# A change to a kernel

A Trainium2 kernel in Tile. Each change is traced through the code before it is run; then its result is given, and at the end why.

## The inputs

From the reference program:

~~~python
D_MODEL = 1024
BATCH = 1
SEQ = 1024
DEPTH = 1
EPS = 1e-6
GMLP_WIDTH = 768
GMLP_GROUPS = 4
GMLP_GROUP_DIM = GMLP_WIDTH // GMLP_GROUPS
GMLP_CHUNK = 128
HEAD_DIM = 64
HEADS_PER_GROUP = 4
DILATED_GROUPS = ((128, 1), (512, 4), (2048, 16))
N_ATTN_GROUPS = 3
N_ATTN_HEADS = N_ATTN_GROUPS * HEADS_PER_GROUP
ATTN_WIDTH = N_ATTN_HEADS * HEAD_DIM
ATTN_OUT_WIDTH = HEADS_PER_GROUP * HEAD_DIM
ATTN_BLOCK = 128
ROPE_THETA = 500000.0
ROT_DIM = HEAD_DIM // 4
N_BRANCHES = 2
IN_WIDTH = 2 * GMLP_WIDTH + 3 * ATTN_WIDTH + N_BRANCHES * D_MODEL
D_FF = 2816
CONV_WIDTH = 3
kernel_name = "hybrid_gmlp_dilated_attn_convffn"
_drawn_inputs = setup_inputs
def setup_inputs(seed: int = 0) -> dict:
    key = jax.random.key(seed)
    ks = jax.random.split(key, 16)
    f32 = jnp.float32
    nrm = lambda k, shape, scale: jax.random.normal(k, shape, f32) * scale
    return {
        "x": nrm(ks[0], (BATCH, SEQ, D_MODEL), 1.0),
        "positions": jnp.broadcast_to(jnp.arange(SEQ, dtype=jnp.int32), (BATCH, SEQ)),
        "mix_norm_g": 1.0 + nrm(ks[1], (DEPTH, D_MODEL), 0.02),
        "w_in": nrm(ks[2], (DEPTH, D_MODEL, IN_WIDTH), D_MODEL ** -0.5),
        "gmlp_norm_g": 1.0 + nrm(ks[3], (DEPTH, GMLP_WIDTH), 0.02),
        "w_spatial": nrm(ks[4], (DEPTH, GMLP_GROUPS, GMLP_CHUNK, GMLP_CHUNK), GMLP_CHUNK ** -0.5),
        "b_spatial": 1.0 + nrm(ks[5], (DEPTH, GMLP_GROUPS, GMLP_CHUNK), 0.1),
        "w_branch_a": nrm(ks[6], (DEPTH, GMLP_WIDTH, D_MODEL), GMLP_WIDTH ** -0.5),
        "w_branch_b": nrm(ks[7], (DEPTH, ATTN_OUT_WIDTH, D_MODEL), ATTN_OUT_WIDTH ** -0.5),
        "w_out": nrm(ks[8], (DEPTH, D_MODEL, D_MODEL), D_MODEL ** -0.5),
        "ffn_norm_g": 1.0 + nrm(ks[9], (DEPTH, D_MODEL), 0.02),
        "w_up": nrm(ks[10], (DEPTH, D_MODEL, 2 * D_FF), D_MODEL ** -0.5),
        "conv_w": nrm(ks[11], (DEPTH, CONV_WIDTH, D_FF), CONV_WIDTH ** -0.5),
        "conv_b": nrm(ks[12], (DEPTH, D_FF), 0.01),
        "w_down": nrm(ks[13], (DEPTH, D_FF, D_MODEL), D_FF ** -0.5),
        "final_norm_g": 1.0 + nrm(ks[14], (D_MODEL,), 0.02),
    }
def setup_inputs(seed=0):
    import zlib
    import numpy as np
    out = dict(_drawn_inputs(seed))
    spreads = {}
    factors = {'mix_norm_g': 4.562,
     'gmlp_norm_g': 8.0,
     'ffn_norm_g': 11.238,
     'conv_b': 31.624,
     'final_norm_g': 8.244}
    for name, (base, spread) in spreads.items():
        noise = np.random.default_rng([zlib.crc32(name.encode()), seed]).standard_normal(out[name].shape)
        drawn = base * np.exp(spread * noise) if base else spread * noise
        out[name] = __import__('jax').numpy.asarray(drawn.astype(out[name].dtype))
    for name, factor in factors.items():
        out[name] = (out[name] * factor).astype(out[name].dtype)
    return out
~~~

## The kernel

This version passes the check below. Parts that the changes do not touch are left out, as marked.

~~~python
from contextlib import ExitStack
from fractions import Fraction
import numpy as np
import concourse.bass as bass
import concourse.tile as tile
from concourse import mybir
from concourse._compat import with_exitstack
from concourse.masks import make_identity
F32 = mybir.dt.float32
F32R = mybir.dt.float32r
BF16 = mybir.dt.bfloat16
I32 = mybir.dt.int32
AF = mybir.ActivationFunctionType
ALU = mybir.AluOpType
PSUM = bass.MemoryType.PSUM
DRAM = bass.MemoryType.DRAM
P = 128
S = 1024
D = 1024
NB = S // P
KT = D // P
HALF = 512
GW = 768
NCT = GW // P
NH = 4
HD = 64
DFF = 2816
NFF = DFF // P
EPS = 1e-6
NEG = -1.0e30
ROT = 16
# ... lines 32 to 38 stand in the diff
    pi = Fraction(
        31415926535897932384626433832795028841971693993751058209749445923078164062862, 10**76
    )
    rest = 1 / (2 * pi)
    parts = []
    for i in range(n):
        unit = Fraction(1, 2 ** (14 + 12 * i))
        c = (rest / unit).__floor__()
        parts.append(float(c * unit))
        rest -= c * unit
    return parts
def input_pairs():
    def by_dim(off, g, dims):
        return [off + 256 * g + 64 * h + d for d in dims for h in range(NH)]
# ... lines 53 to 55 left out
    for p in range(3):
        pairs.append(("zv", p))
# ... lines 58 to 65 left out
    for dt in (0, 1, 2, 3, "zu", 4, 5, 6, 7):
        if dt == "zu":
            for p in range(3):
                pairs.append(("zu", p))
                cols += run(OFF_U + 256 * p, 256)
        else:
            pairs.append(("ga", dt))
# ... lines 73 to 75 left out
def block_kernel(
    ctx: ExitStack,
# ... lines 78 to 93 left out
):
# ... lines 95 to 101 left out
    const = ctx.enter_context(tc.tile_pool(name="const", bufs=1))
    small = ctx.enter_context(tc.tile_pool(name="small", bufs=4))
    r_stack, g0_stack = ExitStack(), ExitStack()
    rpool = r_stack.enter_context(tc.tile_pool(name="rpool", bufs=1, side="right"))
    g0pool = g0_stack.enter_context(
        tc.tile_pool(name="g0pool", bufs=1, side="right", reuse_waits="tile")
    )
    ps_acc = ctx.enter_context(tc.tile_pool(name="ps_acc", bufs=3, space=PSUM))
    ps_tr = ctx.enter_context(tc.tile_pool(name="ps_tr", bufs=2, space=PSUM))
    dram = ctx.enter_context(tc.tile_pool(name="dram", bufs=1, space=DRAM))
# ... lines 112 to 114 left out
    ident = const.tile([P, P], F32, name="ident")
    mhalf = const.tile([P, 1], F32, name="mhalf")
    chan = const.tile([P, 8 + NCT + 4 * NFF + KT], F32, name="chan")
    lower, upper = slice(0, HALF), slice(HALF, D)
    QK = KT // 2
    NK = NFF // 2
# ... lines 121 to 126 left out
    def tr_tile(name):
        return ps_tr.tile([P, HALF], F32, name=name, tag="tr")
# ... lines 129 to 134 left out
    def to_parts(hi, lo, src, lo_eng):
        nc.scalar.activation(hi, src, AF.Copy)
        fn = lambda: lo_eng.tensor_tensor(lo, src, f32(hi), ALU.subtract)
        if written[0] and lo_eng is nc.vector:
            waiting.append(fn)
# ... lines 140 to 142 left out
        for _ in range(min(n, len(waiting))):
            waiting.pop(0)()
    def write_order():
        stack = ExitStack()
        stack.enter_context(
# ... lines 148 to 151 left out
    def end_order(stack):
        low(len(waiting))
        written[0] = False
        stack.close()
    def rms_scale(name, src, width, junk):
        ms = small.tile([P, 1], F32, name=f"ms_{name}", tag="ms")
        nc.scalar.activation(junk, src, AF.Square, accum_out=ms)
        me = small.tile([P, 1], F32, name=f"me_{name}", tag="me")
        nc.gpsimd.tensor_scalar(me, ms, 1.0 / width, EPS, ALU.mult, ALU.add)
        rs = small.tile([P, 1], F32, name=f"rs_{name}", tag="rs")
        nc.gpsimd.tensor_tensor(rs, me, mhalf, ALU.pow)
        return rs
    def load_broadcast(dst, src):
        nc.sync.dma_start(dst, src.partition_broadcast(P).rearrange("q o d -> q (o d)"))
    clock = [0]
    pending = {}
    def after(lag, fn, first=False):
        due = pending.setdefault(clock[0] + lag, [])
        due.insert(0 if first else len(due), fn)
# ... lines 171 to 177 left out
    pe_order = ExitStack()
    pe_order.enter_context(tc.manual_schedule(engines={mybir.EngineType.PE}))
# ... lines 180 to 187 left out
    PAIRS, _ = input_pairs()
    NP_IN = len(PAIRS)
    w_stack, c_in, cx_stack, x_stack = ExitStack(), ExitStack(), ExitStack(), ExitStack()
    yc = w_stack.enter_context(tc.tile_pool(name="yc", bufs=1))
    wt = w_stack.enter_context(tc.tile_pool(name="wt", bufs=5))
    cpool = c_in.enter_context(tc.tile_pool(name="cpool", bufs=1))
    cxp = cx_stack.enter_context(tc.tile_pool(name="cxp", bufs=1))
    xp = x_stack.enter_context(tc.tile_pool(name="xp", bufs=1))
    ps_d_stack = ExitStack()
    ps_d = ps_d_stack.enter_context(tc.tile_pool(name="ps_d0", bufs=3, space=PSUM))
    YC = yc.tile([P, 2, 1024], F32, name="YC")
    X = xp.tile([P, 8, 1024], F32, name="X")
    C = [cpool.tile([P, 2, 1024], F32, name=f"C{i}") for i in range(2)]
    C.append(cxp.tile([P, 2, 1024], F32, name="C2"))
# ... lines 202 to 208 left out
    def in_load(n, which):
        st = wt.tile([P, KT, P], F32, name=f"wr_{n}_{which}", tag="wr")
        nc.sync.dma_start(st, w_in[2 * n + which])
        raws[n, which] = st
    def weight_sums(st_a, st_v, t3s, key, name, t3_tile, sum_eng):
        if name == "P6":
            b11, b12, b22 = (flat(x) for x in (st_a[:, :QK], st_v[:, :QK], st_v[:, QK:]))
            t3s[key] = t3_tile()
            sum_eng.tensor_tensor(t3s[key], b22, b12, ALU.subtract)
            nc.vector.tensor_tensor(b12, b12, b11, ALU.subtract)
            nc.vector.tensor_tensor(b11, b22, b12, ALU.subtract)
        elif name == "P4":
            b21, t2 = flat(st_a[:, QK:]), flat(st_a[:, :QK])
            sum_eng.tensor_tensor(b21, b21, t2, ALU.subtract)
    def weight_src(st_a, st_v, t3s, key, name):
        if name == "P7":
            return t3s.pop(key).rearrange("p (k c) -> p k c", k=QK)
        st = st_a if name in ("P1", "P2", "P6", "P4") else st_v
        return st[:, QK:] if name in ("P2", "P4", "P3") else st[:, :QK]
# ... lines 228 to 237 left out
    def in_split(n, name):
# ... lines 239 to 243 left out
        return (
            lambda: nc.scalar.activation(op[:, 0], src, AF.Copy),
            lambda: nc.vector.tensor_tensor(op[:, 1], src, f32(op[:, 0]), ALU.subtract),
# ... lines 247 to 254 left out
    in_order = [(FIRST, name) for name in ("P1", "P2", "P6", "P7", "P5", "P4")]
    in_order += [(FIRST + 1, "P1"), (FIRST, "P3")]
    in_order += [(FIRST + 1, name) for name in ("P2", "P6", "P7", "P5", "P4", "P3")]
    for n in range(FIRST + 2, NP_IN):
        in_order += [(n, name) for name in ("P1", "P6", "P2", "P7", "P5", "P4", "P3")]
    in_ready = {"load": 0, "op": 0}
    def in_ahead(i, far, look):
        while in_ready["load"] < min(i + far, len(in_order)):
            n, name = in_order[in_ready["load"]]
            if name == "P1" or name == "P6":
                in_load(n, int(name == "P6"))
            in_ready["load"] += 1
# ... lines 267 to 272 left out
    swap0 = wt.tile([P, S], F32, name="ones", tag="swap", bufs=1)
# ... lines 274 to 279 left out
    rows_of = [
        [C[2][:, 0], C[2][:, 1], YC[:, 0], YC[:, 1]], [C[1 + b // 2][:, b % 2] for b in range(4)]
# ... lines 282 to 289 left out
    def load_lead(kt, cs=slice(0, HALF)):
        nc.sync.dma_start(lead_w[kt][:, cs], w_lead[kt, :, cs])
    load_lead(0, slice(0, 256))
    load_x(0, (0,))
    load_lead(0, slice(256, HALF))
    pos = lent[:, 11 * NB * (ROT // 2) :][:, 0:NB].bitcast(I32)
# ... lines 296 to 306 left out
    make_identity(nc, ident)
    warm = acc_tile("warm")
    def warm_up(n):
        for _ in range(n):
            nc.tensor.matmul(warm[:, :P], ident, ident, start=True, stop=True)
    mss, rss = {}, {}
    gate = small.tile([P, 1], F32, name="gate", tag="gate", bufs=1)
    def square_row(h, b):
        if b == 0:
            mss[h] = small.tile([P, 4], F32, name=f"ms_x{h}", tag="ms4", bufs=2)
# ... lines 317 to 319 left out
    def root(h):
        me = small.tile([P, 4], F32, name=f"me_x{h}", tag="me4", bufs=2)
        rs = rss[h] = small.tile([P, 4], F32, name=f"rs_x{h}", tag="rs4", bufs=2)
        for cs in (slice(0, 3), slice(3, 4)):
            n = cs.stop - cs.start
            nc.gpsimd.tensor_scalar(me[:, cs], mss[h][:, cs], 1.0 / D, EPS, ALU.mult, ALU.add)
            nc.gpsimd.tensor_tensor(rs[:, cs], me[:, cs], mhalf.to_broadcast([P, n]), ALU.pow)
    dgs = [YC[:, i, upper] for i in range(2)]
    def diagonal(h):
        for b in range(4):
            dg, rs = dgs[h][:, b * P : (b + 1) * P], rss[h][:, b : b + 1]
            nc.vector.tensor_scalar(dg, ident, rs, (-1.0, 1.0)[h], ALU.mult, ALU.mult)
    def spread(h):
        bc = tr_tile(f"rs_bc{h}")
# ... lines 334 to 344 left out
    def in_left(name, k):
# ... lines 346 to 351 left out
        if name in NEGATED:
            return (
                lambda: nc.scalar.activation(hi, src, AF.Copy, scale=-1.0),
                lambda: nc.vector.scalar_tensor_tensor(
                    lo, src, -1.0, f32(hi), ALU.mult, ALU.subtract
                ),
            )
        return (
            lambda: nc.scalar.activation(hi, src, AF.Copy),
            lambda: nc.vector.tensor_tensor(lo, src, f32(hi), ALU.subtract),
# ... lines 362 to 370 left out
    def raw_left(h, kt, n=2):
# ... lines 372 to 377 left out
        return (
            lambda: nc.scalar.activation(hi, xs, AF.Copy),
            lambda: nc.vector.tensor_tensor(lo, xs, f32(hi), ALU.subtract),
        )
    def scale_x(h, kt, bc):
        xs = x_half(kt, h)
        nc.vector.scalar_tensor_tensor(xs, xs, chan[:, kt : kt + 1], bc, ALU.mult, ALU.mult)
# ... lines 385 to 398 left out
    def c_half(n, i, h):
        kind, g = PAIRS[n]
# ... lines 401 to 406 left out
    def in_turn(n, ap):
        kind, g = PAIRS[n]
# ... lines 409 to 411 left out
    FUNC = {"zv": AF.Gelu, "zu": AF.Gelu}
    LEFT = {"P1": "A11", "P2": "A12", "P6": "S2", "P7": "S3", "P5": "S1", "P4": "A22", "P3": "S4"}
    SHARED = {"P2": "P1", "P4": "P7", "P3": "P5"}
    in_banks = {}
    held = []
    def in_product(n, name):
# ... lines 418 to 420 left out
        elif name == "P1" or n >= 3:
# ... lines 422 to 426 left out
        for i, (w, a, kt) in enumerate(HIGH_FIRST):
# ... lines 428 to 435 left out
        if (n, name) == (FIRST, "P4"):
            held.append(lambda: in_evict(n, name, acc))
# ... lines 438 to 441 left out
    def in_evict(n, name, acc):
        kind, _ = PAIRS[n]
        func = FUNC.get(kind, AF.Copy)
        src = in_turn(n, acc)
        c11, c12, c21, c22 = (c_half(n, i, h) for h in range(2) for i in range(2))
        add = nc.vector.tensor_tensor
        def final(i, h, t):
            if func != AF.Copy:
                nc.scalar.activation(t, t, func)
            in_final(n, i, h)
        if name == "P1":
            nc.scalar.activation(c12, src, AF.Copy)
        elif name == "P6":
            add(c12, c12, src, ALU.add)
        elif name == "P2":
# ... lines 457 to 460 left out
        elif name == "P5":
# ... lines 462 to 471 left out
    def lead_op(kt, a, cs=slice(0, HALF)):
        arena, row = LEAD_ROWS[kt // QK]
        return two(arena, row + kt % QK)[:, a, cs]
    def lead_parts(kt, cs=slice(0, HALF)):
        hi, lo, src = lead_op(kt, 0, cs), lead_op(kt, 1, cs), lead_w[kt][:, cs]
        gain = chan[:, kt : kt + 1]
        return (
            lambda: nc.scalar.activation(hi, src, AF.Copy, scale=gain),
            lambda: nc.vector.scalar_tensor_tensor(
                lo, src, gain, f32(hi), ALU.mult, ALU.subtract
            ),
        )
    def lead_pass(b, kt, p, cs=slice(0, HALF)):
# ... lines 485 to 497 left out
    def lead_step(blocks, kt, cs=slice(0, HALF)):
        for p in range(3):
            for b in blocks:
# ... lines 501 to 503 left out
    def lead_final(b):
        h, c = divmod(b, 4)
        nc.scalar.activation(
            lead_value(b), lead_banks[b], AF.Gelu, scale=rss[h][:, c : c + 1]
        )
    mixd = dram.tile([NCT, P, S], F32, name="mixd")
    gated = dram.tile([2, KT, P, S], F32, name="gated")
    qkd = {(g, o): dram.tile([256, S], F32, name=f"{o}d{g}") for g in GROUPS for o in "qk"}
    zv = {}
    def in_final(n, i, h):
        kind, p = PAIRS[n]
        ct = c_tile(n)
        hs = slice(h * HALF, (h + 1) * HALF)
        if kind == "zv":
            if (i, h) in ((0, 1), (1, 0)):
                for bb in range(2):
                    after(5 + bb if h else 4 + bb, lambda b=4 * h + 2 * bb: turn_v(ct, b))
            if (i, h) == (1, 0):
                for b in range(NB):
                    after(7 + 2 * b, lambda b=b: norm_v(b))
                    after(12 + 2 * b, lambda b=b: spatial(b))
# ... lines 525 to 529 left out
        elif kind == "qc":
            if (i, h) == (1, 0):
                for t, o in enumerate("qk"):
# ... lines 533 to 536 left out
        elif kind == "ga":
            nc.sync.dma_start(gated[i, p, :, hs], ct[:, i, hs])
        else:
            c = 2 * p + i
            ys = ya[:, c, hs]
            nc.vector.tensor_tensor(ys, ys, ct[:, i, hs], ALU.mult)
    def turn_v(ct, b):
        pt = tr_tile(f"vt_{b}")
        for k in range(4):
            o = (b + k // 2) * P
            nc.tensor.transpose(pt[:, k * P : (k + 1) * P], ct[:, k % 2, o : o + P], ident)
        nc.scalar.activation(
            zv["V"][:, b : b + 2], pt.rearrange("p (b c) -> p b c", b=2), AF.Copy
        )
    ms_lead = small.tile([P, NB], F32, name="ms_lead", tag="ms8", bufs=1)
    def square_lead(bs):
        junk = tr_tile(f"sq_{bs[0]}")
# ... lines 554 to 558 left out
        nc.gpsimd.tensor_scalar(ms, ms, 1.0 / GW, EPS, ALU.mult, ALU.add)
    def norm_v(b):
        v = zv["V"][:, b]
        ms = small.tile([P, 1], F32, name=f"ms_v{b}", tag="ms")
        nc.scalar.activation(zv["junk"], v, AF.Square, accum_out=ms)
        me = small.tile([P, 1], F32, name=f"me_v{b}", tag="me")
        nc.gpsimd.tensor_scalar(me, ms, 1.0 / GW, None, ALU.mult)
        nc.gpsimd.tensor_tensor(me, me, ms_lead[:, b : b + 1], ALU.add)
        rs = small.tile([P, 1], F32, name=f"rs_v{b}", tag="rs")
        nc.gpsimd.tensor_tensor(rs, me, mhalf, ALU.pow)
        def scale():
            for t in (lead_value(b), v):
                nc.vector.tensor_scalar(t, t, rs, None, ALU.mult)
        after(2, scale)
    def spatial(b):
# ... lines 574 to 578 left out
        def place(c):
            k, i = where[c]
            os = slice(i * P, (i + 1) * P)
            return vs[k][:, os], pm[k][:, os]
        for c in order:
            k = where[c][0]
            if k not in pm:
                pm[k] = tr_tile(f"pm_{b}_{k}")
            v, acc = place(c)
            if c % 3 == 1:
                for s in range(2):
                    hs = slice(s * 64, s * 64 + 64)
                    nc.tensor.matmul(
                        acc[hs], v[:, hs], wspT[:, (c * 2 + s) // 3, :], start=True, stop=True
# ... lines 593 to 595 left out
        for c in order:
            v, acc = place(c)
            nc.vector.scalar_tensor_tensor(
                v, acc, chan[:, 8 + c : 9 + c], b_bc[:, c, :], ALU.mult, ALU.add
# ... lines 600 to 606 left out
    def open_zv():
        zp = zv["pool"]
        zv["V"] = zp.tile([P, NB, 256], F32, name="V")
# ... lines 610 to 613 left out
        for c in range(2 * NCT):
            g = c * 64 // 192
            nc.sync.dma_start(
                b_bc[(c % 2) * 64 : (c % 2) * 64 + 64, c // 2, :],
                b_spatial[0, g : g + 1, :].partition_broadcast(64).rearrange("q o t -> q (o t)"),
# ... lines 619 to 631 left out
    def turned(n):
        sw = wt.tile([P, S], F32, name=f"swap_{n}", tag="swap", bufs=1)
        t = c_tile(n)[:, 0]
        for r in (0, 64):
            nc.sync.dma_start(sw[r : r + 64], t[64 - r : 128 - r])
        def rope():
            _, g = PAIRS[n]
            for h in range(2):
                def part(ap):
                    hs = slice(h * HALF, (h + 1) * HALF)
                    if not g:
                        return ap[:, hs]
                    r = 4 if g == 1 else 8
                    return ap.rearrange("p (r b j) -> p b r j", r=r, b=2)[:, h]
                cos, sin = (in_turn(n, YC[:, i, h * HALF : (h + 1) * HALF]) for i in range(2))
                nc.vector.tensor_tensor(part(sw), part(sw), sin, ALU.mult)
                nc.vector.tensor_tensor(part(t), part(t), cos, ALU.mult)
                nc.vector.tensor_tensor(part(t), part(t), part(sw), ALU.add)
# ... lines 650 to 664 stand in the diff
            if self.has_prev:
                self.halves = sorted((T - 1, T), key=lambda t: t % KSLOTS)
            self.parts = (0, 1) if self.has_prev else (1,)
            self.blocks = [(h, s) for h in range(NH) for s in self.parts]
            self.name = f"{g}_{T}"
# ... lines 670 to 676 stand in the diff
                    nc.sync.dma_start(t[half * 64 : half * 64 + 64], src)
                got.append(t)
            self.q_raw, self.k_raw = got
        def turn(self):
            qs = self.qs = at.tile([P, NH, P], F32R, name=f"qs_{self.name}", tag="qs", bufs=1)
            nc.scalar.activation(qs, self.q_raw, AF.Copy)
            nc.vector.tensor_tensor(
                qs[64:P], self.q_raw[64:P], f32(qs[64:P]), ALU.subtract
            )
            to_parts(kring[:, self.slot, 0], kring[:, self.slot, 1], self.k_raw, nc.vector)
        def score(self):
            name = self.name
            sc = ps_x.tile([P, 2, 2, 256], F32, name=f"sc_{name}", tag="sc")
            s0, s1 = (t % KSLOTS for t in self.halves)
            for h in range(NH):
                dst = sc[:, h % 2, h // 2, :]
                if self.has_prev:
                    for part in range(2):
                        keys = kring[:, s0 : s1 + 1 : s1 - s0, part, h, :]
                        nc.tensor.matmul(
                            dst, self.qs[:, h, :], keys, start=part == 0, stop=part == 1
                        )
# ... lines 699 to 707 stand in the diff
                o = 0 if self.halves[0] < self.T else P
                mk = mask[:, o : o + 256]
            else:
                mk = mask[:, P : 2 * P]
            if not self.has_prev:
                nc.vector.tensor_tensor(
                    pr_t[:, :, 0:P].rearrange("p (b a) t -> p a b t", a=2), sc[:, :, :, P:256],
                    mk.unsqueeze(1).unsqueeze(1).to_broadcast([P, 2, 2, P]), ALU.add,
                )
            for h in range(NH):
                nc.vector.tensor_tensor_reduce(
                    out=pr_t[:, h, lo:256],
                    in0=sc[:, h % 2, h // 2, 0 : 256 - lo],
                    in1=mk if self.has_prev else pr_t[:, h, 0:P],
                    op0=ALU.add,
                    op1=ALU.max,
                    scale=1.0,
# ... lines 725 to 739 stand in the diff
                pp = tr_tile(f"pp_{self.name}_{q}")
                for i, (h, s) in enumerate(self.blocks[q : q + 4]):
                    nc.tensor.transpose(
                        pp[:, i * P : (i + 1) * P], self.pr[:, h, s * P : (s + 1) * P], ident
                    )
                dst = pT[:, q : q + 4, :]
                src = pp.rearrange("p (i t) -> p i t", i=4)
                if q == 0:
                    nc.scalar.activation(dst, src, AF.Copy)
                else:
# ... lines 750 to 821 stand in the diff
            after(s + 13, self.product)
    def attention(g, ct):
        vts = {}
        def turn_v(T):
            pt = tr_tile(f"avt_{g}_{T}")
            for k in range(4):
                o = (T + k // 2) * P
                nc.tensor.transpose(pt[:, k * P : (k + 1) * P], ct[:, k % 2, o : o + P], ident)
            vt = at.tile([P, 2, 256], F32, name=f"v_{g}_{T}", tag="vt", bufs=4)
            nc.scalar.activation(vt, pt.rearrange("p (t c) -> p t c", t=2), AF.Copy)
# ... lines 832 to 846 stand in the diff
        nc.gpsimd.memset(sign[:, 1::2], -1.0)
        for m in (mask[:, 0:P], mask[:, 2 * P : 3 * P]):
            nc.gpsimd.affine_select(
                out=m, in_=m, compare_op=ALU.is_ge, fill=NEG,
                base=0, pattern=[[1, P]], channel_multiplier=-1,
            )
        def causal(m):
            nc.gpsimd.affine_select(
                out=m, in_=m, compare_op=ALU.is_ge, fill=NEG,
                base=0, pattern=[[-1, P]], channel_multiplier=1,
            )
        def parity_mask():
            pg = tr_tile("pg")
            nc.tensor.matmul(pg[:, :P], sign, sign, start=True, stop=True)
            nc.vector.tensor_scalar(mask2, pg[:, :P], 1.0, -0.5 * NEG, ALU.subtract, ALU.mult)
            causal(mask2)
        causal(mask[:, P : 2 * P])
        after(8, parity_mask)
    wsum = {n: dram.tile([NK, P, HALF], F32, name=f"w{n}") for n in ("T1", "T2", "T3", "T4")}
    wd_raw = {}
    wd = ya = None
    def w_quarter(j, k, kt):
        return w_down_t[:, j * NK + kt, k * HALF : (k + 1) * HALF]
    def wd_load(kt):
        if kt < NK:
            for j in range(2):
                for k in range(2):
                    t = wd.tile([P, HALF], F32, name=f"wd{j}{k}_{kt}", tag=f"wd{j}{k}")
                    nc.sync.dma_start(t, w_quarter(j, k, kt))
                    wd_raw[kt, j, k] = t
    def wd_sums(kt):
# ... lines 878 to 880 left out
        for dst, a, b, op in (
            (b22, b22, b12, ALU.subtract), (b12, b12, b11, ALU.subtract),
            (b11, b22, b11, ALU.add), (b21, b21, b11, ALU.subtract),
# ... lines 884 to 887 left out
    def y_parts(h):
        hs = slice(h * HALF, (h + 1) * HALF)
        for c in range(8):
            t = two(R, 8 * h + c)
            to_parts(t[:, 0], t[:, 1], ya[:, c, hs] if c < NCT else YC[:, c - NCT, hs], nc.vector)
    wstaged, wunits, gates, merged = {}, {}, {}, {}
    def load_b(dt):
        st, cs = wstaged[dt], slice(dt * P, (dt + 1) * P)
        nc.sync.dma_start(st[:, 0:6, :], wa_t[:, :, cs])
        nc.sync.dma_start(st[:, 6:8, :], wb_t[:, :, cs])
# ... lines 898 to 901 left out
    def prep_b(dt):
        if dt < KT:
            his, los = [], []
            for hf in range(2):
                if dt < 2:
                    i = counts["in_op"]
                    counts["in_op"] += 1
                    arena, row = G1, 4 + i % OPS_IN
                else:
                    arena, row = WB_ROWS[dt][hf]
                op = arena[:, row, :].rearrange("p (a k c) -> p a k c", a=2, k=QK)
                hi, lo = op[:, 0], op[:, 1]
                to_parts(hi, lo, wstaged[dt][:, hf * 4 : hf * 4 + 4, :], nc.vector if dt < 2 else nc.gpsimd)
# ... lines 915 to 921 stand in the diff
    def rot_bank(name):
        if not rot_halves:
            t = ps_x.tile([P, 2, HALF], F32, name=name, tag="sc")
            rot_halves.extend((t[:, 1], t[:, 0]))
        return rot_halves.pop()
    def beginning():
        nc.scalar.dma_start(chan, per_channel)
        chain, wide, turns = rot_tables(
            nc, lent, [[YC[:, i, lower], YC[:, i, upper]] for i in range(2)],
            rot_bank, ident, pos, YC,
        )
        def some(n):
            for _ in range(min(n, len(chain))):
                chain.pop(0)()
        halves, first, then = (slice(0, 256), slice(256, HALF)), range(4), range(4, 8)
        nc.scalar.activation(gate, mhalf, AF.Gelu)
        warm_up(9)
        both(lead_parts(0, halves[0]), raw_left(0, 0, 1), lead_parts(0, halves[1]))
        for cs in halves:
            lead_step(first, 0, cs)
        for kt in range(1, QK):
            both(raw_left(0, kt, 1))
            both(lead_parts(kt))
            lead_step(first, kt)
# ... lines 946 to 950 left out
        lead_step(first, 4)
        lead_step(first, 5)
# ... lines 953 to 960 left out
        for p in range(3):
            if p == 1:
                bc0 = spread(0)
            for b in first:
# ... lines 965 to 967 left out
        for b in first:
# ... lines 969 to 989 left out
        for hi, _ in a11:
# ... lines 991 to 999 left out
        for _, lo in a11:
            lo()
        for hi, _ in a12:
# ... lines 1003 to 1007 left out
        for _, lo in a12:
# ... lines 1009 to 1011 left out
        square_lead(first)
# ... lines 1013 to 1018 left out
        in_product(FIRST, "P1")
# ... lines 1020 to 1028 left out
        for hi, _ in s3:
# ... lines 1030 to 1038 left out
    def meanwhile(i):
# ... lines 1040 to 1060 left out
        elif i == 3:
# ... lines 1062 to 1067 left out
            split_of(FIRST + 1, "P1")
            late[FIRST + 1, "P1"][0]()
        elif i == 4:
            late[FIRST + 1, "P1"][1]()
# ... lines 1072 to 1078 left out
            x_stack.close()
            zv["pool"] = zv_stack.enter_context(
                tc.tile_pool(name="zvp", bufs=1, reuse_waits="tile")
# ... lines 1082 to 1099 left out
        elif i == 13:
            for fn in wide[4:10]:
                fn()
        elif i == 14:
            for fn in wide[10:]:
                fn()
        elif i in (15, 16, 17, 18):
            turns.pop(0)()
    ordered = ExitStack()
    ordered.enter_context(
        tc.manual_schedule(engines={mybir.EngineType.DVE, mybir.EngineType.Activation})
    )
    some, steps_left, wide, turns, a22, s3 = beginning()
    for i, (n, name) in enumerate(in_order):
# ... lines 1114 to 1119 stand in the diff
        if i:
            in_product(n, name)
        if (n, name) == (FIRST + 1, "P5"):
            sums_ahead(i)
        meanwhile(i)
        if i == ORDERED:
            ordered.close()
        if n == 2 and name == "P3":
            ps_d_stack.close()
            ps_x = ps_x_stack.enter_context(
                tc.tile_pool(name="ps_x", bufs=1, space=PSUM, reuse_waits="tile")
            )
        if PAIRS[n] == ("v", GROUPS[0]) and name == "P6":
            while pending:
                tick()
            zv_stack.close()
            cx_stack.close()
            open_attention()
        if PAIRS[n] == ("ga", 3) and name == "P3":
# ... lines 1139 to 1148 stand in the diff
        if n == NP_IN - 1 and name == "P1":
            for dt in range(2):
                wstaged[dt] = wt.tile([P, KT, P], F32, name=f"wbs_{dt}", tag="wr")
                load_b(dt)
        if n == NP_IN - 1 and name == "P6":
            y_parts(0)
        if n == NP_IN - 1 and name == "P7":
            y_parts(1)
    drain()
    prep_b(0)
    prep_b(1)
    ya_stack.close()
    c_in.close()
    w_stack.close()
    b_stack, wp_stack, c_stack = ExitStack(), ExitStack(), ExitStack()
    big = ctx.enter_context(tc.tile_pool(name="big", bufs=1, reuse_waits="tile"))
    Y = big.tile([P, 8, 1024], F32, name="Y")
    tp = b_stack.enter_context(tc.tile_pool(name="tp", bufs=4, reuse_waits="tile"))
    leadp = c_stack.enter_context(tc.tile_pool(name="leadp", bufs=1, reuse_waits="tile"))
    lead = leadp.tile([P, 3, 1024], F32R, name="lead", tag="lead")
    wp = wp_stack.enter_context(tc.tile_pool(name="wp", bufs=4, reuse_waits="tile"))
    ps_d = ctx.enter_context(tc.tile_pool(name="ps_d", bufs=3, space=PSUM, reuse_waits="tile"))
# ... lines 1171 to 1190 left out
    def chan_major(acc, unit, h, kts):
        for n, kt in enumerate(kts):
            for i, (a, b) in enumerate(PASSES):
# ... lines 1194 to 1204 left out
    osum = {n: dram.tile([P, QK, HALF], F32, name=f"o{n}") for n in ("T1", "T2", "T3", "T4")}
# ... lines 1206 to 1208 left out
    def wo_load(kt):
        for n, t in enumerate(wo_quarters(kt)):
            c = (n % 2) * HALF
            nc.sync.dma_start(t, w_out_t[:, (n // 2) * QK + kt, c : c + HALF])
    def wo_sums(kt):
        b11, b12, b21, b22 = wo_quarters(kt)
        for dst, a, b, op in (
            (b22, b22, b12, ALU.subtract), (b12, b12, b11, ALU.subtract),
            (b11, b22, b11, ALU.add), (b21, b21, b11, ALU.subtract),
# ... lines 1218 to 1227 left out
    def mix_sums(kt):
        a11, a12, a21, a22 = (mix_quarter(i, j, kt) for i in range(2) for j in range(2))
        tt, sub = nc.vector.tensor_tensor, ALU.subtract
        return (
            lambda: tt(a22, a21, a22, ALU.add),
            lambda: tt(a21, a11, a21, sub),
            lambda: tt(a11, a22, a11, sub),
            lambda: tt(a12, a12, a11, sub),
# ... lines 1236 to 1239 left out
    OSEQ = ("P1", "P2", "P6", "P5", "P3", "P7", "P4")
    B_OF = {"P1": "B11", "P2": "B21", "P6": "T2", "P7": "T3", "P5": "T1", "P4": "T4", "P3": "B22"}
    out_raw, out_ops = {}, {}
    out_done = {"load": 0, "op": 0}
    def out_load(q, st):
# ... lines 1245 to 1251 left out
        nc.sync.dma_start(st, src)
        out_raw[q] = st
# ... lines 1254 to 1272 left out
    def merge(dt, h, pa, pb):
        gt = gates[dt, h]
        nc.vector.tensor_tensor(gt[:, 0, :], gt[:, 0, :], pa, ALU.mult)
        nc.vector.tensor_tensor(gt[:, 1, :], gt[:, 1, :], pb, ALU.mult)
# ... lines 1277 to 1304 left out
    for q in range(2):
        st = wp.tile([P, 8, P], F32, name=f"wos_{q}", tag="wbs", bufs=2)
        out_load(q, st.rearrange("p (k a) c -> p k (a c)", k=2))
# ... lines 1308 to 1353 left out
    wp_stack.close()
    wq = c_stack.enter_context(tc.tile_pool(name="wq", bufs=4, reuse_waits="tile"))
# ... lines 1356 to 1360 left out
    x1d = dram.tile([S, D], F32, name="x1d")
    gd = dram.tile([NFF, P, S], F32, name="gd")
    gsum = {n: dram.tile([NK, P, HALF], F32, name=f"g{n}") for n in ("S1", "S2", "S3")}
# ... lines 1364 to 1367 left out
    def up_load(ff, which):
        st = wq.tile([P, KT, P], F32, name=f"up_{which}_{ff}", tag="upst", bufs=5)
        nc.sync.dma_start(st, w_up[which * NFF + ff])
        upst[ff, which] = st
# ... lines 1372 to 1375 left out
    order = [(ff, name) for name in ("P1", "P2") for ff in LEADS]
    order += [(ff, name) for ff in LEADS[:2] for name in ("P6", "P7", "P5", "P4", "P3")]
    for ff in range(3, NFF):
        ahead = [(ff + 1, "P1"), (ff + 1, "P2")] if ff < NFF - 1 else []
        order += [(ff, "P6"), *ahead[:1], (ff, "P7"), (ff, "P5"), *ahead[1:], (ff, "P4"), (ff, "P3")]
    last_p2 = order.index((NFF - 1, "P2"))
# ... lines 1382 to 1389 left out
    def up_op(ff, name):
        if name == "P5":
# ... lines 1392 to 1396 left out
        lo_eng = nc.vector if name in ("P2", "P5", "P4") or (ff in LEADS and name == "P1") else free
# ... lines 1398 to 1402 left out
    ready = {"load": 0, "op": 0}
    def up_ahead(loads, opened):
        while ready["load"] < min(loads, len(order)):
            ff, name = order[ready["load"]]
            if name in ("P1", "P6"):
                up_load(ff, int(name == "P6"))
            ready["load"] += 1
# ... lines 1410 to 1417 left out
    def turn_h(b, bank):
        xn = xns.pop(b)
        for c in range(2):
            pt = bank(f"ht_{b}_{c}")
            for k in range(4):
                nc.tensor.transpose(
                    pt[:, k * P : (k + 1) * P], xn[c][:, k * P : (k + 1) * P], ident
# ... lines 1425 to 1427 left out
            nc.vector.tensor_tensor(
                dst.rearrange("p (k t) -> p k t", k=4),
                pt.rearrange("p (k t) -> p k t", k=4),
                gain.unsqueeze(2).to_broadcast([P, 4, P]),
                ALU.mult,
# ... lines 1433 to 1436 left out
    def out_ahead(loads, opened):
        while out_done["load"] < min(loads, 14):
            q = out_done["load"]
            if q >= 2:
                st = wq.tile([P, KT, P], F32, name=f"wos_{q}", tag="upst", bufs=5)
                out_load(q, st.rearrange("p (k a) c -> p k (a c)", k=2))
            out_done["load"] += 1
# ... lines 1444 to 1471 left out
    def out_result(name, blk, acc):
        q11, q12, q21, q22 = quarters(blk)
        tt = nc.vector.tensor_tensor
# ... lines 1475 to 1662 left out
        add = nc.vector.tensor_tensor
# ... lines 1664 to 1693 left out
    steps = [(j, kt) for j in range(7) for kt in range(NK)]
# ... lines 1695 to 1702 left out
    def down_load(s):
# ... lines 1704 to 1706 left out
        got = []
# ... lines 1708 to 1731 left out
    def sums_h(b):
        tt, sub = nc.vector.tensor_tensor, ALU.subtract
# ... lines 1734 to 1741 left out
    def beginning_up():
        tt = nc.vector.tensor_tensor
# ... lines 1744 to 1850 left out
    for i, (ff, name) in enumerate(order):
# ... lines 1852 to 1877 left out
        if i == last_p2:
            g0_stack.close()
            dr = dr_stack.enter_context(
                tc.tile_pool(name="dr", bufs=16, side="right", reuse_waits="tile")
# ... lines 1882 to 1951 left out
    def down_done(name, blk, acc):
        q11, q12 = Y[:, blk, lower], Y[:, blk, upper]
        q21, q22 = Y[:, 4 + blk, lower], Y[:, 4 + blk, upper]
        tt = nc.vector.tensor_tensor
# ... lines 1956 to 1985 left out
    for j, name in enumerate(SEQ):
# ... lines 1987 to 1992 left out
        for kt in range(together):
# ... lines 1994 to 1996 left out
            if s == 3:
# ... lines 1998 to 2001 left out
                dp = ctx.enter_context(tc.tile_pool(name="dp", bufs=2, reuse_waits="tile"))
# ... lines 2003 to 2024 left out
    before = EPS
# ... lines 2026 to 2029 left out
        before = me[:, i : i + 1]
# ... lines 2031 to 2033 left out
def rot_tables(nc, lent, wides, bank, ident, pos, out):
    NF = ROT // 2
    W = NB * NF
    ang, sn, cs = (lent[:, i * W : (i + 1) * W] for i in range(3))
    both, pr, s, n = (lent[:, (3 + 2 * i) * W : (5 + 2 * i) * W] for i in range(4))
# ... lines 2039 to 2044 left out
    steps, spreads = [], []
# ... lines 2046 to 2061 left out
    def halves():
# ... lines 2063 to 2080 left out
        nc.scalar.activation(cs, s0, AF.Sin, scale=two_pi)
    steps.append(sines)
    def widen(i, c, rep):
        nc.scalar.activation(
# ... lines 2085 to 2088 left out
            scale=-1.0 if i == 1 and rep < 2 else 1.0,
# ... lines 2090 to 2094 left out
    def turn(i, c):
        pt = bank(f"rot_{i}_{c}")
# ... lines 2097 to 2122 left out
def kernel(**inputs):
# ... lines 2124 to 2128 left out
    for name in _INS:
        a = np.ascontiguousarray(laid[name])
        arrays[f"in_{name}_dram"] = a
        args.append(
            nc.dram_tensor(
# ... lines 2134 to 2136 left out
    for i, (shape, dtype) in enumerate(_OUTS):
        dt = mybir.dt.from_np(np.dtype(dtype))
        args.append(nc.dram_tensor(f"out_{i}_dram", shape, dt, kind="ExternalOutput").ap())
# ... lines 2140 to 2143 left out
~~~

## The check

Each version is built for the chip and then run in the instruction-level simulator with its race detector on. The run must end, and the outputs must be finite and agree with the reference within bounds. A version can fail by a data race, a semaphore race, a deadlock, NaN or inf, wrong values, a read of memory that it has not written, or a refusal by the build. The simulator fills memory that was never written with NaN and refuses most reads of bytes that still belong to an earlier tile. Tile gives a tile its slot at its first write; tiles of one tag take their slots in the order in which the code first writes them, while other ready work may be reordered; a deadlock over slots is found when the kernel is built.

## Change 1, to the kernel above

~~~diff
--- before.py
+++ after.py
@@ -32,7 +32,7 @@
 OFF_U, OFF_V, OFF_Q, OFF_K, OFF_VV, OFF_G = 0, 768, 1536, 2304, 3072, 3840
 GROUPS = (1, 2, 0)
 FIRST = 2
-UW = NH * HD + 2 * NH
+SW = 2 * NH
 KSLOTS = 2
 INV_FREQ = [float(np.float32(500000.0 ** (-i / ROT))) for i in range(0, ROT, 2)]
 def inv_two_pi_parts(n):
@@ -650,15 +650,19 @@
             for r, o, d0 in ((0, "q", 0), (32, "k", 0), (64, "q", 32), (96, "k", 32)):
                 nc.sync.dma_start(qkd[g, o][d0 : d0 + 32, :], t[r : r + 32])
         after(12, rope)
-    scratch = {g: dram.tile([S, UW], F32, name=f"scr{g}") for g in (1, 2)}
+    scratch = {g: dram.tile([S, SW], F32, name=f"scr{g}") for g in (1, 2)}
+    summed_d = {g: dram.tile([256, S], F32, name=f"od{g}") for g in (1, 2)}
+    share_d = dram.tile([3 * NH, S], F32, name="share")
+    def by_channel(t):
+        return t.rearrange("(c p) s -> p c s", p=P)
     def scratch_rows(g, T):
         if g == 1:
             r, bb = T // 2, T % 2
             return scratch[1][bb * HALF + r : (bb + 1) * HALF : 4, :]
         return scratch[2][T::8, :]
     class Attend:
-        def __init__(self, g, T, vts):
-            self.g, self.T, self.vts = g, T, vts
+        def __init__(self, g, T, vts, out):
+            self.g, self.T, self.vts, self.out = g, T, vts, out
             self.has_prev = (g == 0 and T > 0) or (g == 1 and T % 2 == 1)
             self.slot = T % KSLOTS
             self.halves = [T, T]
@@ -670,7 +674,7 @@
         def load(self):
             got = []
             for o in "qk":
-                t = at.tile([P, NH, P], F32, name=f"{o}_{self.name}", tag="qk", bufs=3)
+                t = at.tile([P, NH, P], F32, name=f"{o}_{self.name}", tag="qk", bufs=2)
                 src = qkd[self.g, o][:, self.T * P : (self.T + 1) * P]
                 src = src.rearrange("(d h) t -> d h t", h=NH)
                 for half in range(2):
@@ -699,9 +703,12 @@
                 else:
                     nc.tensor.matmul(dst, self.qs[:, h, :], kring[:, s0, :, h, :], start=True, stop=True)
             lo = 0 if self.has_prev else P
-            st = at.tile([P, UW], F32, name=f"st_{name}", tag="st", bufs=2)
+            if self.g:
+                st = at.tile([P, SW], F32, name=f"st_{name}", tag="st", bufs=2)
+            else:
+                st = stats[:, 0, self.T, :]
             mx = small.tile([P, NH], F32, name=f"mx_{name}", tag="mx")
-            pr_t = at.tile([P, NH, 256], F32, name=f"pr_{name}", tag="pr", bufs=2)
+            pr_t = at.tile([P, NH, 256], F32, name=f"pr_{name}", tag="pr", bufs=1)
             if self.g == 2:
                 mk = mask2
             elif self.has_prev:
@@ -725,15 +732,16 @@
                     scalar=-3.0e38,
                     accum_out=mx[:, h : h + 1],
                 )
-            nm = st[:, 256 : 256 + NH]
-            den = st[:, 256 + NH : 256 + 2 * NH]
+            nm, den = st[:, 0:NH], st[:, NH:SW]
             nc.vector.tensor_scalar(nm, mx, -0.125, None, ALU.mult)
             for h in range(NH):
                 nc.scalar.activation(
                     pr_t[:, h, lo:256], pr_t[:, h, lo:256], AF.Exp,
                     bias=nm[:, h : h + 1], scale=0.125, accum_out=den[:, h : h + 1],
                 )
-            self.st, self.pr = st, pr_t
+            if self.g:
+                nc.sync.dma_start(scratch_rows(self.g, self.T), st)
+            self.pr = pr_t
         def turn_p(self):
             pT = at.tile([P, NH * 2, P], F32, name=f"pT_{self.name}", tag="pT", bufs=1)
             for q in range(0, len(self.blocks), 4):
@@ -750,72 +758,33 @@
                     nc.vector.tensor_copy(dst, src)
             self.pT = pT
         def product(self):
-            pu = ps_x.tile([P, 256], F32, name=f"pu_{self.name}", tag="pu")
+            pu = ps_x.tile([P, 2, P], F32, name=f"pu_{self.name}", tag="pu")
             n = len(self.parts)
-            for i, (h, s) in enumerate(self.blocks):
-                vt = self.vts[self.halves[s]]
-                nc.tensor.matmul(
-                    pu[:, h * HD : (h + 1) * HD],
-                    self.pT[:, i, :],
-                    vt[:, h * HD : (h + 1) * HD],
-                    start=i % n == 0,
-                    stop=i % n == n - 1,
-                )
-            if self.g != 0:
-                nc.vector.tensor_copy(self.st[:, 0:256], pu)
-                nc.sync.dma_start(scratch_rows(self.g, self.T), self.st)
-            else:
-                self.combine(pu)
-        def combine(self, pu):
-            T, st = self.T, self.st
-            others = []
-            for g in (1, 2):
-                t = at.tile([P, UW], F32, name=f"ld_{g}_{T}", tag=f"ld{g}", bufs=1)
-                nc.sync.dma_start(t, scratch[g][T * P : (T + 1) * P, :])
-                others.append(t)
-            srcs = [st] + others
-            nms = [t[:, 256 : 256 + NH] for t in srcs]
-            dens = [t[:, 256 + NH : 256 + 2 * NH] for t in srcs]
-            w = small.tile([P, 3, NH], F32, name=f"w_{T}", tag="w", bufs=2)
-            nmin = small.tile([P, NH], F32, name=f"nmin_{T}", tag="nmin", bufs=2)
-            z = small.tile([P, NH], F32, name=f"z_{T}", tag="z", bufs=2)
-            wd = small.tile([P, 3, NH], F32, name=f"wd_{T}", tag="wd", bufs=2)
-            nc.vector.tensor_tensor(nmin, nms[1], nms[2], ALU.min)
-            nc.vector.tensor_tensor(nmin, nmin, nms[0], ALU.min)
-            for g in range(3):
-                nc.vector.tensor_tensor(w[:, g, :], nmin, nms[g], ALU.subtract)
-            nc.scalar.activation(w, w, AF.Exp)
-            for g in range(3):
-                nc.vector.tensor_tensor(wd[:, g, :], w[:, g, :], dens[g], ALU.mult)
-            nc.vector.tensor_tensor(z, wd[:, 0, :], wd[:, 1, :], ALU.add)
-            nc.vector.tensor_tensor(z, z, wd[:, 2, :], ALU.add)
-            nc.vector.reciprocal(z, z)
-            zb = z.unsqueeze(1).to_broadcast([P, 3, NH])
-            nc.vector.tensor_tensor(w, w, zb, ALU.mult)
-            def v4(ap):
-                return ap.rearrange("p (h d) -> p h d", h=NH)
-            def wb(g):
-                return w[:, g, :].unsqueeze(2).to_broadcast([P, NH, HD])
-            yb = st[:, 0:256]
-            nc.vector.tensor_tensor(v4(yb), v4(pu), wb(0), ALU.mult)
-            for g in (1, 2):
-                o = others[g - 1]
-                nc.gpsimd.tensor_tensor(v4(o[:, 0:256]), v4(o[:, 0:256]), wb(g), ALU.mult)
-                nc.gpsimd.tensor_tensor(yb, yb, o[:, 0:256], ALU.add)
-            after(5, self.turn_y, first=True)
-        def turn_y(self):
-            pt = tr_tile(f"ybt_{self.T}")
-            for c in range(2):
-                nc.tensor.transpose(
-                    pt[:, c * P : (c + 1) * P], self.st[:, c * P : (c + 1) * P], ident
-                )
-            nc.scalar.activation(
-                YC[:, :, self.T * P : (self.T + 1) * P],
-                pt[:, 0:256].rearrange("p (c t) -> p c t", c=2),
-                AF.Copy,
-            )
+            for pair in range(2):
+                for k, s in enumerate(self.parts):
+                    vt = self.vts[self.halves[s]]
+                    for h in (2 * pair, 2 * pair + 1):
+                        r = h % 2 * HD
+                        nc.tensor.matmul(
+                            pu[r : r + HD, pair, :],
+                            vt[:, h * HD : (h + 1) * HD],
+                            self.pT[:, h * n + k, :],
+                            start=k == 0,
+                            stop=k == n - 1,
+                        )
+            nc.scalar.activation(self.columns(), pu, AF.Copy)
+            if self.T == NB - 1 and self.g:
+                nc.sync.dma_start(by_channel(summed_d[self.g]), self.out)
+        def columns(self):
+            T = self.T
+            if self.g == 0:
+                return self.out[:, :, T * P : (T + 1) * P]
+            if self.g == 1:
+                r, bb = T // 2, T % 2
+                return self.out[:, :, bb * HALF + r : (bb + 1) * HALF : 4]
+            return self.out[:, :, T::8]
         def start(self, s):
-            after(max(1, s - 6), self.load)
+            after(max(1, s - 4), self.load)
             after(s, self.turn)
             after(s + 3, self.score)
             after(s + 8, self.turn_p)
@@ -832,15 +801,84 @@
             vts[T], vts[T + 1] = vt[:, 0], vt[:, 1]
         for T, lag in zip(range(0, 8, 2), (5, 7, 10, 12)):
             after(lag, lambda T=T: turn_v(T), first=True)
+        out = at.tile([P, 2, S], F32, name=f"o_{g}", tag="o", bufs=1) if g else YC
         for T in range(8):
-            Attend(g, T, vts).start(4 + 5 * T)
-    at = kring = mask = mask2 = None
+            Attend(g, T, vts, out).start(4 + 5 * T)
+        if not g:
+            after(30, load_stats)
+            after(45, weigh)
+            after(47, turn_share, first=True)
+    def load_stats():
+        for g in (1, 2):
+            nc.sync.dma_start(stats[:, g], scratch[g].rearrange("(t p) c -> p t c", p=P))
+    share = {}
+    def weigh():
+        work = at.tile([P, 2, 256], F32, name="share", tag="vt", bufs=4)
+        W = 3 * NB * NH
+        w, wd, nmin, z = (
+            work[:, i, a : a + n]
+            for i, a, n in ((0, 0, W), (0, W, W), (0, 2 * W, NB * NH), (0, 2 * W + NB * NH, NB * NH))
+        )
+        share["w"], share["t"] = w, work[0:W, 1, 0:P]
+        by_g = w.rearrange("p (g h t) -> p g t h", g=3, h=NH)
+        wd = wd.rearrange("p (g h t) -> p g t h", g=3, h=NH)
+        nmin, z = (ap.rearrange("p (h t) -> p t h", h=NH) for ap in (nmin, z))
+        nms, dens = stats[:, :, :, 0:NH], stats[:, :, :, NH:SW]
+        tt = nc.vector.tensor_tensor
+        tt(nmin, nms[:, 1], nms[:, 2], ALU.min)
+        tt(nmin, nmin, nms[:, 0], ALU.min)
+        for g in range(3):
+            tt(by_g[:, g], nmin, nms[:, g], ALU.subtract)
+        nc.scalar.activation(w, w, AF.Exp)
+        for g in range(3):
+            tt(wd[:, g], by_g[:, g], dens[:, g], ALU.mult)
+        tt(z, wd[:, 0], wd[:, 1], ALU.add)
+        tt(z, z, wd[:, 2], ALU.add)
+        nc.vector.reciprocal(z, z)
+        for g in range(3):
+            tt(by_g[:, g], by_g[:, g], z, ALU.mult)
+    def turn_share():
+        pt = tr_tile("share_t")
+        n = 3 * NB * NH
+        nc.tensor.transpose(pt[0:n, 0:P], share["w"], ident)
+        nc.scalar.activation(share["t"], pt[0:n, 0:P], AF.Copy)
+        nc.sync.dma_start(share_d.rearrange("c (t q) -> (c t) q", q=P), share["t"])
+    def mix_groups(pool):
+        shares = share_d.rearrange("(g c r) s -> g r c s", g=3, r=2)
+        tt = nc.vector.tensor_tensor
+        got = {}
+        def load(h, g):
+            hs = slice(h * HALF, (h + 1) * HALF)
+            wb = pool.tile([P, 2, HALF], F32, name=f"wb_{h}_{g}", tag="wb", bufs=2)
+            for r in range(2):
+                nc.sync.dma_start(wb[r * HD : (r + 1) * HD], shares[g, r, :, hs].partition_broadcast(HD))
+            o = YC[:, :, hs]
+            if g:
+                o = pool.tile([P, 2, HALF], F32, name=f"ob_{h}_{g}", tag="ob", bufs=2)
+                nc.sync.dma_start(o, by_channel(summed_d[g])[:, :, hs])
+            got[h, g] = wb, o
+        def scale(h, g):
+            wb, o = got[h, g]
+            (nc.gpsimd if g else nc.vector).tensor_tensor(o, o, wb, ALU.mult)
+        def add(h, g):
+            tt(got[h, 0][1], got[h, 0][1], got[h, g][1], ALU.add)
+        steps = [(h, g) for h in range(2) for g in range(3)]
+        load(*steps[0])
+        load(*steps[1])
+        for i, (h, g) in enumerate(steps):
+            after(3 + 3 * i, lambda h=h, g=g: scale(h, g))
+            if g:
+                after(6 + 3 * i, lambda h=h, g=g: add(h, g))
+            if i + 2 < len(steps):
+                after(4 + 3 * i, lambda i=i: load(*steps[i + 2]))
+    at = kring = mask = mask2 = stats = None
     def open_attention():
-        nonlocal at, kring, mask, mask2
+        nonlocal at, kring, mask, mask2, stats
         at = at_stack.enter_context(tc.tile_pool(name="at", bufs=2, reuse_waits="tile"))
         kring = at.tile([P, KSLOTS, 2, NH, P], F32R, name="kring", bufs=1)
         mask = at.tile([P, 3 * P], F32, name="mask", bufs=1)
         mask2 = at.tile([P, P], F32, name="mask2", bufs=1)
+        stats = at.tile([P, 3, NB, SW], F32, name="stats", bufs=1)
         sign = at.tile([P, 2, 256], F32, name="sign", tag="vt", bufs=4)[0:1, 0, 0:P]
         nc.gpsimd.memset(mask, 0.0)
         nc.gpsimd.memset(sign[:, 0::2], 1.0)
@@ -915,7 +953,7 @@
                 his.append(hi)
                 los.append(lo)
             wunits[dt] = (his, los)
-    at_stack, zv_stack, ya_stack = ExitStack(), ExitStack(), ExitStack()
+    at_stack, zv_stack, ya_stack, comb_stack = (ExitStack() for _ in range(4))
     ps_x_stack = ExitStack()
     wd_step = 0
     rot_halves = []
@@ -1114,6 +1152,9 @@
         in_ahead(i, 9, 4 if i > 7 else 0)
         if (n, name) != (FIRST + 1, "P5"):
             sums_ahead(i)
+        if PAIRS[n] == ("zu", 2) and name == "P1":
+            comb_stack.close()
+            wd = ya_stack.enter_context(tc.tile_pool(name="wd", bufs=2, reuse_waits="tile"))
         if PAIRS[n][0] == "zu" and name == "P1":
             for c in range(2 * PAIRS[n][1], 2 * PAIRS[n][1] + 2):
                 nc.sync.dma_start(ya[:, c, :], mixd[c])
@@ -1139,10 +1180,12 @@
             drain()
             at_stack.close()
             ps_x_stack.close()
-            wd = ya_stack.enter_context(tc.tile_pool(name="wd", bufs=2, reuse_waits="tile"))
             yap = ya_stack.enter_context(tc.tile_pool(name="yap", bufs=1, reuse_waits="tile"))
             ya = yap.tile([P, NCT, S], F32, name="ya")
-        if wd is not None and name in ("P1", "P5"):
+            mix_groups(
+                comb_stack.enter_context(tc.tile_pool(name="comb", bufs=2, reuse_waits="tile"))
+            )
+        if wd is not None and name in (("P1", "P5") if n > NP_IN - 4 else ("P1", "P2", "P5")):
             wd_sums(wd_step - 1)
             wd_load(wd_step)
             wd_step += 1
~~~

### Trace

1. Hunks in order.
 - `UW` (264) becomes `SW` (8).
 - `scratch` shrinks to [1024, 8]; new DRAM tiles `summed_d`, `share_d`; `Attend` gains `out`.
 - Tag `qk` goes from 3 buffers to 2, and loads start at `s - 4`.
 - `st` is a small tile for g 1 and 2 and a slice of `stats` for g 0; `pr` goes from 2 buffers to 1.
 - `nm`/`den` move to columns 0:4 and 4:8, and the statistics go to DRAM from `score`.
 - `product` swaps its operands and writes `pu` [128, 2, 128] channel-major; `combine`/`turn_y` go; `columns` is added.
 - `attention` makes `out`; `load_stats`, `weigh`, `turn_share`, `mix_groups` are added; `stats` is allocated.
 - `comb_stack` is added; pool `wd` opens later, at `("zu", 2)` P1, with more steps per pair.

2. Product layout. Transposing `pr` puts keys on partitions in `pT`, so `vt[:, h*64:(h+1)*64]` stationary and `pT` moving give [64 channels, 128 queries]. Index `h * n + k` matches `blocks`, built head first and then part: h=0, n=2 gives 0,1; h=3 gives 6,7; with n=1, h alone. `self.halves[s]` still uses the part number (1 when alone). Both operands are F32, as in the removed matmul.

3. Do the interleaved groups clear each other? For pair 0 the issue order is h0 k0 start, h1 k0 start, h0 k1, h1 k1, all in one bank. The Trainium skill's PSUM page says a start clears the bits of the bank only over the quadrants written. h0 writes partitions 0–63 and h1 64–127, so neither clears the other. Pair 1's starts clear bits of pair 0 after it has finished; data stay. Both contractions use all 128 rows, so these are column tiles of one row tile, which may share a bank.

4. `columns()`. g=1, T=0: columns 0:512:4, 128 of them; T=7: r=3, bb=1, 515:1024:4, ceil(509/4)=128. g=2: T::8, 128. These equal the row sets of `scratch_rows`. Partition r+d with index pair is channel pair*128 + (h%2)*64 + d = h*64+d, the order `YC` needs. Over eight T all 1024 columns are written before the store at `T == NB - 1`.

5. Tag `o`, one buffer: can o_2 be needed before o_1 is stored? o_1's store comes at tick 4+35+13=52; o_2's first write at delta+17. The single `kring` already forces delta: group 1's T=7 scores at 42 read slot 0, which group 2's T=0 turn rewrites at delta+4. Hence delta is about 38 or more, and 55 exceeds 52. Group 0 writes `YC` instead.

6. Does `YC` still hold cos/sin when g 0 writes it at tick 17, not 22? `rope` reads it, but `qkd` of group 0, which `rope`'s DMAs fill, is first read at tick 1, both before and after the change. So all of that group's rope stands earlier in code, and group 0 is last in `GROUPS`.

7. `pr` with one buffer. T's last read is `turn_p` at s+8; T+1's first write is `score` at (s+5)+3, the same tick. `start` for T appends its entries before T+1's, so the transposes come first in PE order. No cycle. `pT` has the same relation at s+13, product before the next `turn_p`.

8. `qk` with two buffers: T's q and k load, `turn` reads both at s, T+1 loads at s+5-4 = s+1. No low part in `to_parts` is deferred here, since `written[0]` is set only later, by `write_order`. T=0 loads at max(1,0)=1, as before.

9. Statistics. Group 0 fills `stats[:, 0, T, :]`, last at tick 42. `load_stats` at 30 reads `scratch`; group 2's last write is at 42 of its own clock. The old `combine` at delta+17 read rows that group 2 stored at 52, so delta is at least 35, and 65 exceeds 42. "(t p) c -> p t c" puts token T*128+p in [p, T], matching g 0. `weigh` at 45 follows.

10. `weigh`. W=96; w 0:96, wd 96:192, nmin 192:224, z 224:256 fit in 256. Each view is [128, 8, 4]. With nm = -m, nmin = -M, w = exp(m_g - M), z the reciprocal of the sum of w·den: the same combination as removed. All 96 columns are written before Exp reads them.

11. The `vt` slot for `share`: the fifth tile after g 0's four. v_0_0 is last read by the T=2 product at 4+10+13=27, before 45, so the slot frees by PE work already earlier. `turn_share` at 47 transposes [128, 96] to [96, 128]; row (g,h,t) goes to `share_d` row 4g+h, column t*128+q. `pt[0:96, 0:128]` is exactly what is written.

12. `mix_groups`. "(g c r) s" splits h into 2c+r, matching pair c and half r; the broadcast [64, 2, 512] fills both halves of `wb`. Slots: step i scales at 3+3i; the load for i+2 at 4+3i follows it. `ob`: step 4 loads at 10, step 1's add is at 9; step 5 loads at 13, step 2's add at 12. Adds follow the scale of `YC`: h=0 at 3, first add 9; h=1 scale 12, adds 18 and 21.

13. Does tick 21 come before `comb_stack.close()`? Between `("ga",3)` P3 and `("zu",2)` P1 lie 14 products. The code that ticks is left out. The delta of at least 38 over three pairs (21 products) per attention group, if those 768-wide q, k, v parts are spread evenly, means about two ticks a product, so roughly 28. Likely enough, not proven by printed lines.

14. `wd` steps. The widths give 23 pairs: zu 2 is n=18, ga 4–7 are 19–22. `NP_IN - 4` is 19, so n=18 and 19 take 3 each and 20–22 take 2: 12 steps. Loads 0–10 are done by step 10 and `wd_sums(10)` comes at step 11. Exactly enough. Pool order yap, comb, close comb, wd is nested properly.

15. Space. at: 18,560 bytes of old tags become about 17,200 with `o` 8192 and `stats` 768. comb is 16 KiB, as large as `wd`, which no longer coexists. Gpsimd operands are all SBUF. `y_parts` reads `YC` at the last pair, after the adds.

16. Weighing: indices, slots, flags and counts close. The riskiest new access is `comb` work up to tick 21 before its pool closes, supported by the tick rate that `kring` implies; next the one `o` buffer, closed by `after(s + 13, self.product)` against `kring`'s spacing. The forecast is a pass, with the unseen tick rate as the remaining doubt.

Verdict before the run: it passes the check (chance of passing: 83 in 100).

### Result

The version passed the check. It also gave the right result on a Trainium2 chip.

## Why change 1 passed

A near version produced NaN or inf:

~~~text
NonfiniteError: wT2_160 has 65536 nan elements, 100%
~~~

From that version to this one:

~~~diff
--- before.py
+++ after.py
@@ -1186,5 +1186,5 @@
                 comb_stack.enter_context(tc.tile_pool(name="comb", bufs=2, reuse_waits="tile"))
             )
-        if wd is not None and name in ("P1", "P5"):
+        if wd is not None and name in (("P1", "P5") if n > NP_IN - 4 else ("P1", "P2", "P5")):
             wd_sums(wd_step - 1)
             wd_load(wd_step)
~~~

The easiest place to break is the number of `wd` steps. The old code opened `wd` at the end of `("ga", 3)`, so seven pairs followed and `("P1", "P5")` gave 14 steps. The change opens it at `("zu", 2)` P1, which leaves five pairs, n = 18 to 22. Each step runs `wd_sums(wd_step - 1)` and then `wd_load(wd_step)`, so summing all of `NK` = 11 slices takes 12 steps.

The line `(("P1", "P5") if n > NP_IN - 4 else ("P1", "P2", "P5"))` with `NP_IN` = 23 gives three steps at n = 18 and 19 and two at n = 20 to 22: 12, so `wd_sums(10)` is reached.

The near version has 10 steps: its last is `wd_sums(8)` and `wd_load(9)`, so slices 9 and 10 are never summed. Its message counts 65536 elements, all NaN, which is one [128, 512] slice of the tile named `f"w{n}"` with n = "T2". Likely it is a read of slice 9 or 10; the message names no index, and the stores in `wd_sums` are left out. The rule comes from the code's count and from the check's NaN fill.

Slots, flags and layouts of the new attention path also close.

The trace in hindsight. The forecast was right. Step 14 decided it: n = 18 and 19 at three steps, 20 to 22 at two, 12 in all, with `wd_sums(10)` at the last. Recounted: `pu` groups, the `o` spacing (55 against 52), W = 96, add ticks 9, 12, 18 and 21, tag bytes 18,560 against 17,216.

Step 13 rested on a tick rate in left-out code. The pass shows that closing `comb_stack` before `("zu", 2)` does no harm here; it does not prove the tick rate. Step 14 also leaned on the left-out lines of `wd_sums` for `wd_sums(-1)`. The final step ranked the `comb` ticks as the riskiest access, while the near version broke on the step count, which step 14 had already closed.

To carry over. When a change opens a pool later and its work is metered one step per loop event, recount the steps left against the slices needed, including the extra step by which the sums trail the loads.
